# A change to a kernel

A Trainium2 kernel in Tile. Each change is traced through the code before it is run; then its result is given, and at the end why.

## The inputs

From the reference program:

~~~python
D_MODEL = 2048
BATCH = 1
SEQ = 512
DEPTH = 1
DEC_BATCH = 1
DEC_SEQ = 64
PAST_LEN = 512
CHUNK = 64
N_HEADS = 8
HEAD_DIM = 128
ATTN_W = N_HEADS * HEAD_DIM
CONV_GROUPS = 8
CONV_CH = D_MODEL - ATTN_W
CONV_WIDTH = 3
IN_COLS = 3 * ATTN_W + 3 * CONV_CH
D_FF = ((8 * D_MODEL + 3 * 256 - 1) // (3 * 256)) * 256
QBLOCK = 128
EPS = 1e-6
kernel_name = "stick_breaking_shortconv_hybrid_stream_step"
_drawn_inputs = setup_inputs
def setup_inputs(seed: int = 0) -> dict:
    key = jax.random.key(seed)
    ks = jax.random.split(key, 20)
    f32 = jnp.float32
    nrm = lambda k, shape, s: jax.random.normal(k, shape, f32) * s
    return {
        "x_prompt": nrm(ks[0], (BATCH, SEQ, D_MODEL), 1.0),
        "x_sample": nrm(ks[1], (DEC_BATCH, DEC_SEQ, D_MODEL), 1.0),
        "cache_k": nrm(ks[2], (DEPTH, DEC_BATCH, PAST_LEN, N_HEADS, HEAD_DIM), 1.0),
        "cache_v": nrm(ks[3], (DEPTH, DEC_BATCH, PAST_LEN, N_HEADS, HEAD_DIM), 1.0),
        "state_conv": nrm(ks[4], (DEPTH, DEC_BATCH, CONV_WIDTH - 1, CONV_CH), 1.0),
        "g_norm1": 1.0 + nrm(ks[5], (DEPTH, D_MODEL), 0.01),
        "w_in": nrm(ks[6], (DEPTH, D_MODEL, IN_COLS), D_MODEL ** -0.5),
        "g_q": 1.0 + nrm(ks[7], (DEPTH, HEAD_DIM), 0.01),
        "g_k": 1.0 + nrm(ks[8], (DEPTH, HEAD_DIM), 0.01),
        "conv_w": nrm(ks[9], (DEPTH, CONV_WIDTH, CONV_CH), CONV_WIDTH ** -0.5),
        "g_attn_out": 1.0 + nrm(ks[10], (DEPTH, ATTN_W), 0.01),
        "g_conv_out": 1.0 + nrm(ks[11], (DEPTH, CONV_CH), 0.01),
        "w_out": nrm(ks[12], (DEPTH, D_MODEL, D_MODEL), D_MODEL ** -0.5),
        "g_norm2": 1.0 + nrm(ks[13], (DEPTH, D_MODEL), 0.01),
        "w_gate": nrm(ks[14], (DEPTH, D_MODEL, D_FF), D_MODEL ** -0.5),
        "w_up": nrm(ks[15], (DEPTH, D_MODEL, D_FF), D_MODEL ** -0.5),
        "w_down": nrm(ks[16], (DEPTH, D_FF, D_MODEL), D_FF ** -0.5),
    }
def setup_inputs(seed=0):
    import zlib
    import numpy as np
    out = dict(_drawn_inputs(seed))
    spreads = {}
    factors = {'g_norm1': 3.739,
     'g_q': 8.0,
     'g_k': 5.404,
     'g_attn_out': 47.129,
     'g_conv_out': 43.536,
     'g_norm2': 31.593,
     'state_conv': 3.977}
    for name, (base, spread) in spreads.items():
        noise = np.random.default_rng([zlib.crc32(name.encode()), seed]).standard_normal(out[name].shape)
        drawn = base * np.exp(spread * noise) if base else spread * noise
        out[name] = __import__('jax').numpy.asarray(drawn.astype(out[name].dtype))
    for name, factor in factors.items():
        out[name] = (out[name] * factor).astype(out[name].dtype)
    return out
~~~

## The kernel

This version passes the check below. Parts that the changes do not touch are left out, as marked.

~~~python
import heapq
import math
from contextlib import ExitStack
import concourse.bass as bass
import concourse.tile as tile
from concourse import mybir
from concourse.masks import make_identity
from concourse._compat import with_exitstack
F32 = mybir.dt.float32
F32R = mybir.dt.float32r
AF = mybir.ActivationFunctionType
ALU = mybir.AluOpType
PSUM = bass.MemoryType.PSUM
P = 128
TP = 512
TS = 64
T = TP + TS
HALF = T // 2
# ... lines 19 to 23 left out
NG = 8
# ... lines 25 to 33 left out
DC = D // 256
SLOTS = 7
FORMS = 7
STD = 2
# ... lines 38 to 44 left out
def down_calls():
    done, calls, gone = [0] * DC, [], 0
    for d, a, b in DOWN:
        assert done[d] == a and b <= gone + SLOTS
        done[d] = b
        calls.append([p + SLOTS for p in range(gone, min(done)) if p + SLOTS < NFP])
        gone = min(done)
# ... lines 52 to 80 left out
):
# ... lines 82 to 93 left out
    tmp = ctx.enter_context(tc.tile_pool(name="tmp", bufs=2, side="left"))
# ... lines 95 to 98 left out
    acon = tc.alloc_tile_pool(name="acon", bufs=1, side="left")
# ... lines 100 to 138 left out
    def weight_parts(raw, hi, lo, a, b, lo_eng):
        nc.scalar.copy(out=hi[:, a:b], in_=raw[:, a:b])
# ... lines 141 to 175 left out
    def split(hi, lo, src, lo_eng=None):
        nc.scalar.copy(out=hi, in_=src)
        (lo_eng or nc.vector).tensor_tensor(out=lo, in0=src, in1=hi.bitcast(F32), op=ALU.subtract)
    def parts(name):
        t = tmp.tile([P, 2, HALF], F32R, tag="hl", name=name)
# ... lines 181 to 201 left out
    nc.vector.tensor_scalar(out=mneg, in0=m01, scalar1=-NEG, scalar2=NEG, op0=ALU.mult, op1=ALU.add)
# ... lines 203 to 207 left out
    nc.vector.tensor_scalar(out=sneg, in0=s01, scalar1=-NEG, scalar2=NEG, op0=ALU.mult, op1=ALU.add)
    ps_z = tc.alloc_tile_pool(name="ps_z", bufs=1, space=PSUM)
    def misc(name):
        return ps_z.tile([P, 512], F32, tag="misc", name=name, bufs=2)
# ... lines 212 to 224 left out
    def turn_vectors():
        ps = misc("ps_vec")
# ... lines 227 to 262 left out
    def turn_samples(c):
        k0, k1 = SCH[c]
        pss = misc(f"psx_s{c}")
# ... lines 266 to 268 left out
    def turn_x(kt, c, k, sc, pss):
# ... lines 270 to 274 left out
        elif kt < KD - 1:
            st = hpool.tile([P, T], F32, tag="st", name=f"st{kt}", bufs=7)
        else:
            st = rpool.tile([P, T], F32, tag="R", name=f"st{kt}", bufs=2)
        nc.scalar.copy(out=st[:, :TP], in_=psx)
        ks_ = kt - SCH[sc][0]
        nc.scalar.copy(out=st[:, TP:], in_=pss[:, ks_ * TS : (ks_ + 1) * TS])
        stores.append((kt, st))
        st = st.rearrange("p (i t) -> p i t", i=2)
# ... lines 284 to 291 left out
    def square(c, i):
        src = xin[c][:, i, :] if i < 4 else xsn[c]
        r = src.shape[0]
        acc = ssx[:r, i, c : c + 1]
        if i < 4 and c >= len(XCH) - 2:
            nc.vector.scalar_tensor_tensor(out=src, in0=src, scalar=1.0, in1=src, op0=ALU.mult, op1=ALU.mult,
                                           accum_out=acc)
        else:
            nc.scalar.activation(out=src, in_=src, func=AF.Square, accum_out=acc)
    LAG = 3
    stores = []
    with tc.manual_schedule(engines={mybir.EngineType.Activation, mybir.EngineType.DVE, mybir.EngineType.SP}):
# ... lines 304 to 327 left out
        for kt in range(KD + LAG):
# ... lines 329 to 338 left out
            if kt == 0:
                psg = misc("ps_g1")
# ... lines 341 to 347 left out
            if kt == 14:
                nc.scalar.copy(out=hi1[:, :1024], in_=raws[1][:, :1024])
# ... lines 350 to 365 left out
        nc.vector.tensor_scalar(out=ssr, in0=ssr, scalar1=1.0 / D, scalar2=EPS, op0=ALU.mult, op1=ALU.add)
        rst = rpool.tile([P, 5], F32, name="rst")
        nc.gpsimd.tensor_tensor(out=rst, in0=ssr, in1=nhalf, op=ALU.pow)
    def row_scale():
        psr = misc("ps_r1")
        psr2 = misc("ps_r1s")
# ... lines 372 to 378 left out
    def rsqrt_mean(dst, src, n, width, ms=None, t=None):
        if ms is None:
            ms = tmp.tile([P, HALF], F32, tag="ms", name="ms", bufs=1)[:, :width]
            t = tmp.tile([P, HALF], F32, tag="t", name="t", bufs=1)[:, :width]
        y = tmp.tile([P, HALF], F32, tag="y", name="y")[:, :width]
        nc.vector.tensor_scalar(out=ms, in0=src, scalar1=1.0 / n, scalar2=EPS, op0=ALU.mult, op1=ALU.add)
        nc.scalar.activation(out=y, in_=ms, func=AF.Ln)
        nc.scalar.activation(out=y, in_=y, func=AF.Exp, scale=-0.5)
        nc.vector.tensor_tensor(out=t, in0=y, in1=y, op=ALU.mult)
        nc.vector.scalar_tensor_tensor(out=t, in0=t, scalar=-0.5, in1=ms, op0=ALU.mult, op1=ALU.mult)
        nc.vector.scalar_tensor_tensor(out=dst, in0=t, scalar=1.5, in1=y, op0=ALU.add, op1=ALU.mult)
    def channel_sums(src_hi, src_lo, a, b, name):
        ps = misc(name)[:, : b - a]
# ... lines 392 to 421 left out
    def add_squares(acc, src, first):
        if first:
            nc.scalar.activation(out=acc, in_=src, func=AF.Square)
        else:
            sq = tmp.tile([P, HALF], F32, tag="sq", name="sqm")
            nc.scalar.activation(out=sq, in_=src, func=AF.Square)
            nc.gpsimd.tensor_tensor(out=acc, in0=acc, in1=sq, op=ALU.add)
    turns = {}
    def put_mix(g, i, src, gcol, acc, first):
        turns["mx"] = turns.get("mx", 0) + 1
        if "mx" in bt and turns["mx"] % 3 == 0:
            t = bt["mx"]
        else:
            t = tmp.tile([P, 2, HALF], F32R, tag="hl", name="mx")
        nc.scalar.activation(out=t[:, 0], in_=src, func=AF.Copy, scale=gcol)
        add_squares(acc, src, first)
# ... lines 438 to 475 left out
    def group_scale(acc, dst, rows_of):
        four = cpool.tile([P, 2, 2, HALF], F32R, tag="uc", name="sqg")
        for i, (a, b) in enumerate(HALVES):
            sh, sl = four[:, i, 0], four[:, i, 1]
            split(sh, sl, acc[:, a:b])
            yield rows_of
            ss = channel_sums(sh, sl, a, b, "ssg")
            ms, t = (tmp.tile([P, HALF], F32, tag=tag, name=tag + "g") for tag in ("r", "sq"))
            rsqrt_mean(dst[:, a:b], ss, 8 * P, HALF, ms, t)
# ... lines 485 to 517 left out
    def norm_evac(name, gcol, dst_f, dst_hi, dst_lo, first, after=None):
        E = t1.tile([P, T], F32, tag="E", name=f"E{name}", bufs=2)
        def rest(a, b, sh, sl):
# ... lines 521 to 524 left out
            r = tmp.tile([P, HALF], F32, tag="r", name="r")
# ... lines 526 to 532 left out
        def evac(ps, a, b):
            nc.vector.tensor_tensor(out=E[:, a:b], in0=ps, in1=R1[:, a:b], op=ALU.mult)
            sq = tmp.tile([P, HALF], F32, tag="sq", name="sq")
            sh, sl = parts("sq")
            nc.scalar.activation(out=sq, in_=E[:, a:b], func=AF.Square)
            split(sh, sl, sq)
            pipe.spawn(rest(a, b, sh, sl))
        return evac
    def to_tokens(src, name, dst):
        pa = misc(f"{name}a")
# ... lines 543 to 546 left out
        pb = misc(f"{name}b")
        nc.tensor.transpose(pb[:, :P], src[:, T - P : T], ident)
        nc.scalar.copy(out=dst[:, 4, :], in_=pb[:, :P])
    def softplus(dst, ps, scratch):
# ... lines 551 to 553 left out
        nc.vector.scalar_tensor_tensor(out=dst, in0=ps, scalar=0.0, in1=scratch, op0=ALU.max, op1=ALU.add)
    kw = dict(start=False, skip_group_check=True)
    def attend(h, st):
# ... lines 557 to 573 left out
        for b in (2, 1, 0):
# ... lines 575 to 582 left out
            if b == 2:
                nc.gpsimd.tensor_tensor(out=pb[2][:, P:], in0=pb[2][:, P:], in1=pb[3], op=ALU.add)
# ... lines 585 to 587 left out
            if b == 1:
                nc.gpsimd.tensor_tensor(out=pb[1][:, P:], in0=pb[1][:, P:], in1=pb[2], op=ALU.add)
# ... lines 590 to 592 left out
        zs = misc("zs")
# ... lines 594 to 597 left out
        nc.scalar.copy(out=zc, in_=zs[:, TS : TS + 320])
# ... lines 599 to 603 left out
        def weights(b):
            for i in ((2, 3) if b == 2 else (b,)):
                nc.vector.scalar_tensor_tensor(out=zb[i][:, :P], in0=zb[i][:, :P], scalar=0.0, in1=mneg,
                                               op0=ALU.min, op1=ALU.add)
# ... lines 608 to 629 left out
        po = misc("po")
# ... lines 631 to 635 left out
        nc.scalar.copy(out=o_attn[h][:, :TP], in_=po)
# ... lines 637 to 643 left out
        for b in (2, 1, 0):
            nc.gpsimd.tensor_tensor(out=sums[:, b * TS : (b + 1) * TS], in0=sums[:, (b + 1) * TS : (b + 2) * TS],
                                    in1=sp[:, (b + 1) * TS : (b + 2) * TS], op=ALU.add)
        split(sh, sl, sp)
        yield 18
        cz = misc("cz")
# ... lines 650 to 655 left out
        nc.vector.tensor_tensor(out=ws[:, TS:], in0=cz[:, :320], in1=zc, op=ALU.add)
        nc.vector.scalar_tensor_tensor(out=ws[:, 320:], in0=ws[:, 320:], scalar=0.0, in1=sneg,
                                       op0=ALU.min, op1=ALU.add)
        nc.scalar.activation(out=ws[:, TS:], in_=ws[:, TS:], func=AF.Exp)
        yield 16
        os_ = misc("os")
# ... lines 662 to 664 left out
        nc.scalar.copy(out=o_attn[h][:, TP:], in_=os_[:, TS:P])
# ... lines 666 to 677 left out
        st.update(vtok=vtok, vh=vh, vl=vl)
    def keys_cached(st, lag):
        yield lag
        kc = misc("kc")
# ... lines 682 to 684 left out
        nc.scalar.copy(out=st["kcT"], in_=kc)
    def head(h):
        st = {}
# ... lines 688 to 721 left out
    def open_b():
        pipe.flush()
        t1.release()
        bt["pool"] = bpool = tc.alloc_tile_pool(name="bpool", bufs=1, reuse_waits="tile", side="left")
# ... lines 726 to 728 left out
        bt["acc"] = acon.tile([P, T], F32, tag="ac", name="acc_c")
# ... lines 730 to 745 left out
            nc.gpsimd.tensor_copy(u[:, TP + 2 + r : TP + 3 + r], col("st", r * NG + g))
# ... lines 747 to 751 left out
    def end_u(g):
# ... lines 753 to 756 left out
        for r in (1, 2):
            nc.vector.scalar_tensor_tensor(out=c, in0=u[:, r : UW - 2 + r], scalar=col("cw", r * NG + g), in1=c,
                                           op0=ALU.mult, op1=ALU.add)
    def put_o(g, i, t):
# ... lines 761 to 765 left out
        put_mix(g, i, t, col("gc", g), bt["acc"][:, a:b], g == 0)
    def conv_group(g):
        gates = []
        def evac_gc(ps, a, b):
            t = tmp.tile([P, HALF], F32, tag="sq", name="gcr")
# ... lines 771 to 777 left out
        def evac_gb(ps, a, b):
# ... lines 779 to 782 left out
            t = tmp.tile([P, HALF], F32, tag="y", name="gbr")
# ... lines 784 to 789 left out
    CU = [x for g in range(STD, NG, 2) for x in (("u", g), ("u", g + 1), ("b", g))]
    NCU = len(CU)
    CU += [("o", d) for d in range(DC)]
    cstart = [3 * AW + CW, 3 * AW + 2 * CW, 3 * AW, 3 * AW + P]
    cfree, cregion, cst, coper = [], {}, {}, {}
    cwanted = [(n, c) for n in range(NCU) for c in range(2)] + [(n, None) for n in range(NCU, len(CU))]
    cturn = [0]
    def call_columns(gone):
        cfree.extend(gone)
        while cwanted:
# ... lines 800 to 807 left out
            if c is None:
                d = CU[n][1]
# ... lines 810 to 814 left out
            else:
                c0 = cstart[c + 2 * (CU[n][0] == "b")] + CU[n][1] * P
# ... lines 817 to 820 left out
    def conv_prepare(n, p_):
        st, tt, m = cst.setdefault(n, {"left": 7, "gone": []}), nc.vector.tensor_tensor, NP if n < NCU else NH // 2
        gone, early = st["gone"], n < NCU
# ... lines 824 to 827 left out
        at = st["at"]
        if first_sum or not early and p_ == 6:
# ... lines 830 to 833 left out
            if not early:
                tt(out=own, in0=a21, in1=a22, op=ALU.add)
            tt(out=a21, in0=a21, in1=a11, op=ALU.subtract)
            if not early:
                tt(out=a11, in0=own, in1=a11, op=ALU.subtract)
            elif p_ == 6:
                tt(out=own, in0=a21, in1=a22, op=ALU.add)
        if not early and p_ == 3:
            tt(out=at[3], in0=at[3], in1=at[6], op=ALU.subtract)
        src = at[p_]
        cturn[0] += 1
        whl = wpool.tile([P, 2, NP, P], F32R, tag=("whi", "wlo")[cturn[0] % 2], name="whl")[:, :, :m]
        coper[n, p_] = whl
        nc.scalar.copy(out=whl[:, 0], in_=src)
        if first_sum and p_ == 7:
            tt(out=at[6], in0=at[7], in1=at[4], op=ALU.add)
        tt(out=whl[:, 1], in0=src, in1=whl[:, 0].bitcast(F32), op=ALU.subtract)
        gone.append(p_)
        if early and p_ in (6, 7) and not first_sum:
            tt(out=at[5], in0=at[6], in1=st["a11"], op=ALU.add)
            tt(out=at[3], in0=st["a12"], in1=at[6], op=ALU.subtract)
        if p_ == 4 or (p_ in (2, 6, 7) and all(q in gone for q in (2, 6, 7)) if early else p_ == 3):
            c = int(p_ == 4)
            q = cregion.pop((n, c))[0]
            if n < NCU or (n, 1 - c) not in cregion:
                call_columns([q])
    ft = {}
    def conv_frames(n, p_, j):
        if n >= NCU:
            t = ft[p_][:, j]
            return t[:, 0, :], t[:, 1, :]
        if p_ in (5, 6, 7, 4):
            q = {5: 0, 6: 1, 7: 2, 4: 3}[p_]
            t = bt[q][:, j] if q else xt[j][:, 0, 1]
            return t[:, 0, :], t[:, 1, :]
        return x_two(2 * j + (p_ > 1), int(p_ == 3))
    def conv_multiply(ps, n, p_, start):
        whl, m = coper.pop((n, p_)), NP if n < NCU else NH // 2
        for j in range(m):
            xh, xl = conv_frames(n, p_, j)
            for q, (w_, x_) in enumerate(((0, xh), (1, xh), (0, xl))):
                mm(ps, whl[:, w_, j, :], x_, start=(start and j == 0 and q == 0), stop=(j == m - 1 and q == 2),
                   skip_group_check=True)
            pipe.tick()
    def conv_run(n, p_):
        st, (kind, g) = cst[n], CU[n]
        def kept(tag):
            t = tmp.tile([P, HALF], F32, tag=tag, name="part", bufs=None if tag == "r" else 1)
            nc.scalar.copy(out=t, in_=st["y"])
            return t
        def done(c, i, ps, part=None):
            a, b = HALVES[i]
            tag = {(0, 0): "sq", (1, 1): "y"}.get((c, i), "r") if kind == "u" else "y"
            if kind == "o":
                x = x2(2 * g + c)[:, a:b]
                if part is None:
                    nc.scalar.copy(out=x, in_=ps)
                else:
                    nc.vector.tensor_tensor(out=x, in0=ps, in1=part, op=ALU.add)
                return
            t = st[c, i] = tmp.tile([P, HALF], F32, tag=tag, name="cv")
            if part is not None:
                nc.vector.tensor_tensor(out=t, in0=ps, in1=part, op=ALU.add)
                ps = t
            nc.vector.tensor_tensor(out=t, in0=ps, in1=R1[:, a:b], op=ALU.mult)
            if kind == "b":
                put_o(g + c, i, t)
            elif (1 - c, i) in st:
                if i:
                    begin_u(g)
                put_u(a, b, st[0, i], st[1, i])
        if p_ == 1:
            st["y"] = ps_pj.tile([P, HALF], F32, tag="pj", name="psy")
            conv_multiply(st["y"], n, 1, True)
            st["p1"] = kept("r" if n == NCU else "ms")
        elif p_ == 2:
            x = (misc("psx3") if n == NCU else ps_z.tile([P, 512], F32, tag="z0", name="psx2"))[:, :HALF]
            conv_multiply(x, n, 2, True)
            done(0, 0, x, st["p1"])
        elif p_ == 6:
            conv_multiply(st["y"], n, 6, False)
            st["u2"] = kept("r" if n == NCU + 1 else "t")
# ... lines 916 to 927 stand in the diff
            if kind == "u":
                end_u(g)
        st["left"] -= 1
        if not st["left"]:
            del cst[n]
    def load_forms(tile_, at, f):
        ft[f] = tile_[:, at : at + NH // 2]
        nc.sync.dma_start(out=ft[f].bitcast(F32), in_=form_dram[f - 1].rearrange("j f p t -> p j f t"))
    def open_out():
        xpool.release()
        bt["y"] = ypool = tc.alloc_tile_pool(name="ypool", bufs=1, reuse_waits="tile", side="right")
        x2t.extend(ypool.tile([P, 2, T], F32, tag=f"y{j}", name=f"x2_{j}") for j in range(NP))
        bt["m"] = tc.alloc_tile_pool(name="mpool", bufs=1, reuse_waits="tile", side="right")
        bt["mc"] = bt["m"].tile([P, 2, NG, 2, HALF], F32R, name="mixc")
        bt["R"] = rpool.tile([P, T], F32, tag="R", name="R_c", bufs=2)
        pipe.spawn(load_rest())
        pipe.spawn(state_out())
        pipe.spawn(group_scale(bt["acc"], bt["R"], 7), 7 * 28)
    def load_rest():
        for i in range(2):
            yield 80
            nc.sync.dma_start(out=bt["mc"][:, i].bitcast(F32), in_=mix_dram[i].rearrange("k f p t -> p k f t"))
    def add_x(d):
        nc.gpsimd.dma_start(out=x2t[d], in_=xt_dram[2 * d : 2 * d + 2].rearrange("k p t -> p k t"), accum_op=ALU.add)
    def state_out():
        yield 6
        pst = misc("ps_state")
        nc.tensor.transpose(pst[:32, :P], cstate.rearrange("p a r g -> p (a r g)"), ident)
        cst = rpool.tile([32, P], F32, name="cst")
        nc.scalar.copy(out=cst, in_=pst[:32, :P])
        nc.sync.dma_start(out=conv_prompt[0, 0].rearrange("r (g c) -> (r g) c", c=P), in_=cst[:16, :])
        nc.sync.dma_start(out=conv_sample[0, 0].rearrange("r (g c) -> (r g) c", c=P), in_=cst[16:, :])
    x2t = []
    def x2(kt):
        return x2t[kt // 2][:, kt % 2, :]
    for g in range(STD):
        conv_group(g)
    for j in range(NP):
        nc.sync.dma_start(out=xt[j][:, 0, 1].bitcast(F32), in_=xs_dram[0, j].rearrange("f p t -> p f t"))
    pipe.flush()
# ... lines 968 to 974 stand in the diff
            corder += [(n, 5), (n + 1, 5), (n, 4), (n, 3), (n + 1, 4), (n + 1, 3)]
        elif n == NCU + 1:
            pass
        elif n == NCU + 2:
# ... lines 979 to 985 stand in the diff
    begin = [(), (3, 4), (5,), (6, 7), (8,), (), (9,), (10, 11), (12,)]
    turn_mode = ExitStack()
    for k_, (n, p_) in enumerate(corder):
        if (n, p_) == (NCU - 1, 1):
            turn_mode.enter_context(tc.manual_schedule(engines={mybir.EngineType.SP}))
        if k_ == len(begin) - 1:
            start_mode.close()
        conv_run(n, p_)
        for q in begin[k_] if k_ < len(begin) else range(k_ + 4, min(k_ + 5, len(corder))):
            conv_prepare(*corder[q])
        if n == NCU - 1 and p_ in (6, 7, 4):
            q = {6: 1, 7: 2, 4: 3}[p_]
            t = bt["pool"].tile([P, NH, 2, HALF], F32R, tag=f"t{q}", name=f"forms{q}")
            for at, f in enumerate({1: (1, 2), 2: (6, 7), 3: (5, 3)}[q]):
                load_forms(t, 4 * at, f)
            if p_ == 7:
# ... lines 1002 to 1008 stand in the diff
        if k_ == len(corder) - 4:
            split_weight(nc.vector)
    turn_mode.close()
    ypool, mpool, mc, R_c = (bt[n] for n in ("y", "m", "mc", "R"))
    def out_proj(two, R, after=None):
        for c in range(D // 256):
            whi, wlo = next_weight()
            for j in range(2):
                kt = 2 * c + j
                for i, (a, b) in enumerate(HALVES):
                    ps = ps_pj.tile([P, HALF], F32, tag="pj", name="pjo")
                    product(ps, whi, wlo, slice(j * P, (j + 1) * P), two, 8, i)
                    t = tmp.tile([P, HALF], F32, tag="r", name="po")
                    nc.vector.tensor_tensor(out=t, in0=ps, in1=R[:, a:b], op=ALU.mult)
                    nc.vector.tensor_tensor(out=x2(kt)[:, a:b], in0=t, in1=x2(kt)[:, a:b], op=ALU.add)
                if after:
                    after(kt)
    pipe.flush()
    bt["pool"].release()
    cpool.release()
    apool.release()
    acon.release()
    h2pool = tc.alloc_tile_pool(name="h2pool", bufs=1, reuse_waits="tile", side="left")
    SB = 2 * FORMS
    h2s = [h2pool.tile([P, n * SB, HALF], F32R, tag=f"s{n}", name=f"h2_s{n}") for n in (2, 1)]
    h2z = h2pool.tile([P, 3 * KD - 3 * SB, HALF], F32R, tag="z", name="h2_z")
    places = [h2s[0][:, q, :] for q in range(2 * SB)] + [h2z[:, q, :] for q in range(6)]
    places += [h2s[1][:, q, :] for q in range(SB)]
    h2a = [(places[2 * k], places[2 * k + 1]) for k in range(KD)]
    b22s = [(places[2 * k], places[2 * k + 1]) for k in range(KD, KD + NP)]
    b12pool = tc.alloc_tile_pool(name="b12pool", bufs=1, reuse_waits="tile", side="left")
    b12h = b12pool.tile([P, NP, HALF], F32R, name="b12h")
    b12l = b12pool.tile([P, NP, HALF], F32R, name="b12l")
    acc2t = b12pool.tile([P, 2, HALF], F32, tag="acc2", name="acc2")
    acc2 = [acc2t[:, i, :] for i in range(2)]
    def h2(kt, i):
        if i == 0:
            return h2a[kt]
        return b22s[kt // 2] if kt % 2 else (b12h[:, kt // 2, :], b12l[:, kt // 2, :])
    def after_b2(kt):
        for i, (a, b) in enumerate(HALVES):
            hi, lo = h2(kt, i)
            src = x2(kt)[:, a:b]
            nc.scalar.activation(out=hi, in_=src, func=AF.Copy, scale=col("g2", kt))
            nc.vector.scalar_tensor_tensor(out=lo, in0=src, scalar=col("g2", kt), in1=hi.bitcast(F32),
                                           op0=ALU.mult, op1=ALU.subtract)
            if kt == 0:
                nc.scalar.activation(out=acc2[i], in_=src, func=AF.Square)
            else:
                sq = tmp.tile([P, HALF], F32, tag="sq", name="sq2")
                nc.scalar.activation(out=sq, in_=src, func=AF.Square)
                nc.gpsimd.tensor_tensor(out=acc2[i], in0=acc2[i], in1=sq, op=ALU.add)
        if kt % 4 == 3:
            m = kt // 4
            for k in (4 * m, 4 * m + 2):
                nc.sync.dma_start(out=x2_dram[k : k + 2].rearrange("k p t -> p k t"), in_=x2t[k // 2])
    out_proj(lambda k, i: (mc[:, i, k, 0, :], mc[:, i, k, 1, :]), R_c, after_b2)
    R2 = rpool.tile([P, T], F32, tag="R", name="R2", bufs=2)
    parts2 = []
    for i in range(2):
        sh, sl = parts("sq2")
        split(sh, sl, acc2[i])
        parts2.append((sh, sl))
    def row_scale2():
        for i, (a, b) in enumerate(HALVES):
            ss = channel_sums(*parts2[i], a, b, "ss2")
            rsqrt_mean(R2[:, a:b], ss, D, HALF)
    mpool.release()
    tpool = tc.alloc_tile_pool(name="tpool", bufs=1, reuse_waits="tile", side="right")
    t12 = tpool.tile([P, 2, NP - 1, 2, HALF], F32R, name="t12")
    t12z = tpool.tile([P, 2, 2, HALF], F32R, tag="t12z", name="t12z")
    t34 = []
    def frame_sum(p_, j, f):
        q = {5: 0, 6: 1, 7: 0, 4: 1}[p_]
        return t34[j][:, q, f, :] if p_ in (7, 4) else t12[:, q, j, f, :] if j < NP - 1 else t12z[:, q, f, :]
    turn = [0]
    def ps_tile(name):
        turn[0] += 1
        if turn[0] % 2:
            return ps_pj.tile([P, HALF], F32, tag="pj", name=name)
        return ps_z.tile([P, 512], F32, tag=f"z{turn[0] // 2 % 3}", name=name)[:, :HALF]
    def frame_sums():
        for j in range(NP):
            ev, od = x2(2 * j), x2(2 * j + 1)
            ge, go = col("g2", 2 * j), col("g2", 2 * j + 1)
            b11 = tmp.tile([P, HALF], F32, tag="ms", name="b11", bufs=1)
            b22 = tmp.tile([P, HALF], F32, tag="t", name="b22", bufs=1)
# ... lines 1096 to 1112 left out
    stage0 = [lambda: tmp.tile([P, 2, HALF], F32R, tag="hl", name="form"),
              lambda: rpool.tile([P, 2, HALF], F32R, tag="R", name="form_R", bufs=2),
              lambda: tmp.tile([P, 2, HALF], F32R, tag="hl", name="form"),
              lambda: b12pool.tile([P, 2, HALF], F32R, tag="acc2", name="form_b")]
    def put_form(fp, n, src):
        if fp == NFP - 1 and n > 3:
            t = spare.pop(0)()
        elif fp == 0 and stage0:
            t = stage0.pop(0)()
        else:
            t = tmp.tile([P, 2, HALF], F32R, tag="hl", name="form")
# ... lines 1124 to 1146 left out
            del hid[fp]
        if fp == NFP - 1 and (c, i) in ((0, 1), (1, 0)):
            if i:
                pipe.spawn(last_forms())
            return
        if (c, i) != (0, 1):
            put_form(fp, {(0, 0): 1, (1, 0): 2, (1, 1): 3}[c, i], h[c, i])
        if "t1" not in h and (0, 0) in h and (0, 1) in h:
            h["t1"] = h[0, 0]
            both(h[0, 1], h[0, 0], h["t1"])
            put_form(fp, 5, h["t1"])
        if "t2" not in h and "t1" in h and (1, 1) in h:
            both(h[0, 1], h[1, 1], h[0, 1])
            put_form(fp, 7, h[0, 1])
            h["t2"] = h[1, 1]
            both(h[1, 1], h["t1"], h["t2"])
            put_form(fp, 6, h["t2"])
        if "t2" in h and (1, 0) in h:
            both(h[1, 0], h["t2"], h[1, 0])
            put_form(fp, 4, h[1, 0])
            del hid[fp]
    def finish(kind, fp, c, i, ps, part=None):
        a, b = HALVES[i]
        if kind == "gate":
            s = gates[c, i] = tmp.tile([P, HALF], F32, tag="r" if i else "y", name="gs")
        else:
            s = tmp.tile([P, HALF], F32, tag="sq", name="ut") if c == i else h2pool.tile([P, HALF], F32, tag="hx", name="ux", bufs=2)
        if part is None:
            nc.vector.tensor_tensor(out=s, in0=ps, in1=R2[:, a:b], op=ALU.mult)
        else:
            nc.vector.tensor_tensor(out=s, in0=ps, in1=part, op=ALU.add)
            nc.vector.tensor_tensor(out=s, in0=s, in1=R2[:, a:b], op=ALU.mult)
        if kind == "gate":
            nc.scalar.activation(out=s, in_=s, func=AF.Silu)
            return
        nc.vector.tensor_tensor(out=s, in0=s, in1=gates.pop((c, i)), op=ALU.mult)
        hid.setdefault(fp, {})[c, i] = s
        put_forms(fp, c, i)
    def wide(kind, hold=None):
        pss = {}
        for kk in range(2):
            whi, wlo = next_weight()
            for i, j in ((1, 0), (1, 1), (0, 0), (0, 1)):
                if kk == 0:
                    pss[j, i] = ps_tile("pw")
                for k in range(8):
                    xh, xl = h2(8 * kk + k, i)
                    for n, (w_, x_) in enumerate(((whi, xh), (wlo, xh), (whi, xl))):
                        mm(pss[j, i], w_[:, k, j * P : (j + 1) * P], x_,
                           start=(kk == 0 and k == 0 and n == 0), stop=(kk == 1 and k == 7 and n == 2))
                    pipe.tick()
                if kk == 1:
                    finish(kind, 0, j, i, pss[j, i])
            if hold and kk == 0:
                hold()
    region = {}
    free = []
    wanted = [(0, 0), (1, 0), (0, 1), (1, 1)] + [(n, c) for n in range(2, NGU) for c in range(2)]
    wanted += [(n, None) for n in range(NGU, len(UNITS))]
    def room(n, c):
        if c is not None:
            return [h for h in free if h == ("AB"[c], n % 2)]
        if UNITS[n][3] <= 4:
            lone = [h for h in free if (h[0], 1 - h[1]) not in free]
            return (lone or free)[-1:]
        both = [[(t, 0), (t, 1)] for t in "AB" if (t, 0) in free and (t, 1) in free]
        return both[0] if both else []
    hold = []
    def load_columns(gone=(), one=False):
        free.extend(gone)
        while wanted and room(*wanted[0]) and (one or not hold):
            n, c = wanted.pop(0)
            one = False
            kind, i, a, m = UNITS[n]
            w = {"gate": w_gate, "up": w_up, "down": w_down}[kind]
            halves = room(n, c)
            for h in halves:
                free.remove(h)
            t = raw_tile[halves[0][0]]
            t = t[:, halves[0][1], :] if len(halves) == 1 else t.rearrange("p h e -> p (h e)")
# ... lines 1227 to 1233 stand in the diff
                region[n, 0], region[n, 1] = (v[:, :, :, 0, :], halves), (v[:, :, :, 1, :], ())
            else:
                region[n, c] = t.rearrange("p (j s c) -> p j s c", s=2, c=P), halves
    pipe.spawn(frame_sums(), 20)
    wide("gate", row_scale2)
    load_columns([("A", 0)])
    wide("up", lambda: load_columns([("A", 1)]))
    pipe.flush()
    b12pool.release()
    w2pool = tc.alloc_tile_pool(name="w2pool", bufs=1, reuse_waits="tile", side="left")
    raw_tile["B"] = w2pool.tile([P, 2, 2048], F32, name="raw_b")
    load_columns([("B", 0), ("B", 1)])
    slots = {}
    def frames(n, p_):
        kind, _, a, m = UNITS[n]
        if kind == "down":
            return [(slots[a + j][p_ - 1][:, 0, :], slots[a + j][p_ - 1][:, 1, :]) for j in range(m)]
        if p_ < 3:
            return h2a[p_ - 1 :: 2]
        if p_ == 3:
            return b22s
        return [(frame_sum(p_, j, 0), frame_sum(p_, j, 1)) for j in range(m)]
    NU = len(UNITS)
    order = [(0, 1), (0, 2), (1, 1), (1, 2), (0, 6), (0, 7), (0, 5), (0, 3), (0, 4), (1, 6), (1, 7), (1, 5)]
    for n in range(1, NU):
        if n == NGU - 2:
            order += [(n + 1, 1), (n + 1, 2), (n, 3), (n + 1, 6), (n + 1, 7), (n + 1, 5), (n, 4)]
            continue
        if n == NGU - 1:
            order += [(n, 3), (n, 4), (n + 1, 1), (n + 1, 2), (n + 1, 6), (n + 1, 7), (n + 1, 5)]
            continue
        if n + 1 < NU:
            order.append((n + 1, 1))
        order += [(n, 3), (n, 4)] if n + 1 < NU else [(n, 4), (n, 3)]
        if n + 1 < NU:
            order += [(n + 1, p_) for p_ in (2, 6, 7, 5)]
    unit = {}
    operand = {}
    slot_turn = [0]
    def weight_sums(n):
        st, m, tt = unit[n], UNITS[n][3], nc.vector.tensor_tensor
        st["a21"], st["a22"] = (region[n, 1][0][:, :, q, :] for q in range(2))
        st["s1"] = w2pool.tile([P, NP, P], F32, tag="s1", name="s1")[:, :m]
        tt(out=st["s1"], in0=st["a21"], in1=st["a22"], op=ALU.add)
        yield
        tt(out=st["a21"], in0=st["a21"], in1=st["a11"], op=ALU.subtract)
        yield
        tt(out=st["a11"], in0=st["s1"], in1=st["a11"], op=ALU.subtract)
        yield 6
        tt(out=st["a12"], in0=st["a12"], in1=st["a11"], op=ALU.subtract)
        yield 3
    summing = []
    def prepare(n, p_):
        st = unit.setdefault(n, {"summed": -1})
        m = UNITS[n][3]
        if p_ == 1:
            st["a11"], st["a12"] = (region[n, 0][0][:, :, q, :] for q in range(2))
        if p_ == 6:
            while st["summed"] != 6:
                one_sum(n)
        if p_ == 3:
            while st["summed"] != 3:
                one_sum(n)
        src = {1: "a11", 2: "a12", 3: "a12", 4: "a22", 5: "s1", 6: "a11", 7: "a21"}[p_]
        slot_turn[0] += 1
        whl = wpool.tile([P, 2, NP, P], F32R, tag=("whi", "wlo")[slot_turn[0] % 2], name="whl")[:, :, :m]
        split(whl[:, 0], whl[:, 1], st[src])
        operand[n, p_] = whl
        if n >= NGU:
            if p_ == 1:
                summing.append(n)
            if summing and p_ != 2:
                k = summing[0]
                if unit[k]["summed"] != 6 or p_ == 6:
                    one_sum(k)
                if unit[k]["summed"] == 3:
                    summing.pop(0)
        if p_ in (3, 4):
            st["gone"] = st.get("gone", 0) + 1
            if n < NGU:
                load_columns(region.pop((n, p_ - 3))[1])
            elif st["gone"] == 2:
                load_columns(region.pop((n, 0))[1])
    def one_sum(n):
        st = unit[n]
# ... lines 1319 to 1328 left out
    def run(n, p_):
        st = unit[n]
        kind, fp = UNITS[n][:2]
        def kept(tag):
            t = tmp.tile([P, HALF], F32, tag=tag, name="part", bufs=1)
            nc.scalar.copy(out=t, in_=st["y"])
            return t
        def done(c, i, ps, part=None):
            if kind != "down":
                finish(kind, fp, c, i, ps, part)
            elif n in last:
                store_y(n, c, i)
        def add(c, i, ps, part=None):
            if kind != "down":
                return
            if n in first:
                if part is not None:
                    nc.vector.tensor_tensor(out=acc[fp, c, i], in0=ps, in1=part, op=ALU.add)
                else:
                    nc.scalar.copy(out=acc[fp, c, i], in_=ps)
                return
            if ps is not None:
                nc.vector.tensor_tensor(out=acc[fp, c, i], in0=ps, in1=acc[fp, c, i], op=ALU.add)
            if part is not None:
                nc.gpsimd.tensor_tensor(out=acc[fp, c, i], in0=acc[fp, c, i], in1=part, op=ALU.add)
# ... lines 1354 to 1356 left out
        if p_ == 1:
            st["y"] = ps_pj.tile([P, HALF], F32, tag="pj", name="psy")
            multiply(st["y"], n, 1, True)
            st["p1"] = kept("ms")
        elif p_ == 2:
            x = ps_z.tile([P, 512], F32, tag="z0", name="psx2")[:, :HALF]
            multiply(x, n, 2, True)
            add(0, 0, x, st["p1"])
            done(0, 0, x, st["p1"])
        elif p_ == 6:
            multiply(st["y"], n, 6, False)
            st["u2"] = kept("ms" if n == NGU - 1 else "t")
            if later:
                add(1, 0, None, st["u2"])
        elif p_ == 7:
            st["w"] = ps_z.tile([P, 512], F32, tag=f"z{n % 2 + 1}", name="psw")[:, :HALF]
            multiply(st["w"], n, 7, True)
            if later:
                add(1, 1, st["w"])
        elif p_ == 5:
            multiply(st["y"], n, 5, False)
            u4 = kept("acc")
            add(1, 1, None if later else st["w"], u4)
            done(1, 1, st["w"], u4)
        elif p_ == 3:
            multiply(st["y"], n, 3, False)
            add(0, 1, st["y"])
            done(0, 1, st["y"])
        else:
            multiply(st["w"], n, 4, False)
            add(1, 0, st["w"], None if later else st["u2"])
            done(1, 0, st["w"], st["u2"])
# ... lines 1389 to 1394 left out
    acc = {}
    both, one = {}, {}
    down = {}
    def take_blocks(d):
# ... lines 1399 to 1403 left out
        elif d < 3:
            t = down["t"] if d == 1 else ypool.tile([P, 4, HALF], F32, tag=f"y{NP - 1}", name=f"acc{d}")
            two = [t[:, 0:2, :], t[:, 2:4, :]]
        elif d < 6:
            four = [pool.tile([P, HALF], F32, tag=tag, name=f"acc{d}", bufs=2)
                    for pool, tag in (((tmp, "y"), (tmp, "r")) if d == 4 else ((tmp, "sq"), (h2pool, "hx")))
                    for _ in range(2)]
            for q, ap in enumerate(four):
                acc[d, q // 2, q % 2] = ap
            return
        else:
            pool, tag = (tmp, "hl") if d == 6 else (rpool, "R")
            two = [pool.tile([P, 2, HALF], F32, tag=tag, name=f"acc{d}", bufs=2) for _ in range(2)]
        for c, t in enumerate(two):
            both[d, c] = t
            for i in range(2):
                acc[d, c, i] = t[:, i, :]
# ... lines 1421 to 1429 left out
    def add_residual(d):
        for c in range(2):
            for i, (a, b) in enumerate(HALVES):
                nc.gpsimd.dma_start(out=acc[d, c, i], in_=x2_dram[2 * d + c][:, a:b], accum_op=ALU.add)
# ... lines 1434 to 1445 left out
        slots[p] = [t[:, 2 * f : 2 * f + 2, :] for f in range(FORMS)]
        nc.sync.dma_start(out=t.bitcast(F32), in_=hid_dram[p].rearrange("f p t -> p f t"))
    def store_y(n, c, i):
        d = UNITS[n][1]
        src, cs, f0 = acc[d, c, i], slice((2 * d + c) * P, (2 * d + c + 1) * P), HALVES[i][0]
# ... lines 1451 to 1463 left out
        elif (d, c) in one:
            rest = both[d, c].rearrange("p i t -> p (i t)")[:, 2 * P : 2 * P + 2 * r], 2 * P
        one[d, c] = i
        def work():
            yield 4 if quick else 9
            po = misc("pot")[:, : 3 * P]
# ... lines 1470 to 1476 left out
            nc.scalar.copy(out=ob, in_=po[:, : 2 * P].rearrange("p (i c) -> p i c", c=P))
            if rest:
                obs = down["pool"].tile([2 * r, P], F32, tag="obs", name="obs", bufs=4)
                nc.scalar.copy(out=obs[:nr], in_=po[:nr, 2 * P :])
# ... lines 1481 to 1497 left out
    for k_, (n, p_) in enumerate(order):
# ... lines 1499 to 1506 left out
        for p in turned.get((n, p_), ()):
# ... lines 1508 to 1522 left out
        if p_ == 2:
            for d in residual.get(n, ()):
# ... lines 1525 to 1558 left out
~~~

## The check

Each version is built for the chip and then run in the instruction-level simulator with its race detector on. The run must end, and the outputs must be finite and agree with the reference within bounds. A version can fail by a data race, a semaphore race, a deadlock, NaN or inf, wrong values, a read of memory that it has not written, or a refusal by the build. The simulator fills memory that was never written with NaN and refuses most reads of bytes that still belong to an earlier tile. Tile gives a tile its slot at its first write; tiles of one tag take their slots in the order in which the code first writes them, while other ready work may be reordered; a deadlock over slots is found when the kernel is built. The race detector takes semaphore waits and drains, with what follows from them, as order. Queue order serves between TensorE's matmuls and transposes, except in the row-tile case below; on another engine it does not order a compute instruction's write after an earlier compute instruction's read, whatever the distance. It also counts as data races, when nothing orders them, two engines on one PSUM bank and 32-partition quadrant, reads included; two matmuls from different row tiles of one tiling mode into one bank and quadrant; and two Pool instructions in which different Q7 cores both read or both write the same 16 partitions, the cores being counted from each operand's start partition. A wait on an engine's compute instruction covers its earlier compute instructions. Most reads of SBUF or PSUM bytes last written under another tensor's name are refused, padding included.

## Change 1, to the kernel above

~~~diff
--- before.py
+++ after.py
@@ -916,12 +916,20 @@
         elif p_ == 7:
             st["w"] = ps_z.tile([P, 512], F32, tag=f"z{n % 2 + 1}", name="psw")[:, :HALF]
             conv_multiply(st["w"], n, 7, True)
+        elif p_ == 5 and n == 0:
+            x = misc("psx5")[:, :HALF]
+            conv_multiply(x, n, 5, True)
+            st["p5"] = tmp.tile([P, HALF], F32, tag="sq", name="part5")
+            nc.scalar.copy(out=st["p5"], in_=x)
+            u4 = tmp.tile([P, HALF], F32, tag="acc", name="part", bufs=1)
+            nc.gpsimd.tensor_tensor(out=u4, in0=st["p5"], in1=st["u2"], op=ALU.add)
+            done(1, 1, st["w"], u4)
         elif p_ == 5:
             conv_multiply(st["y"], n, 5, False)
             done(1, 1, st["w"], kept("acc"))
         elif p_ == 3:
             conv_multiply(st["y"], n, 3, False)
-            done(0, 1, st["y"])
+            done(0, 1, st["y"], st.get("p5"))
         else:
             conv_multiply(st["w"], n, 4, False)
             done(1, 0, st["w"], st["u2"])
@@ -968,7 +976,7 @@
     open_units()
     corder = [(0, 1), (0, 2), (1, 1), (1, 2), (0, 7), (0, 6), (0, 5), (0, 3), (0, 4), (1, 6), (1, 7), (1, 5)]
     for n in range(2, len(CU)):
-        if n == NCU - 1:
+        if n in (NCU - 1, len(CU) - 1):
             corder += [(n, 1), (n - 1, 3), (n - 1, 4), (n, 6), (n, 7), (n, 5), (n, 2), (n, 4), (n, 3)]
         elif n == NCU:
             corder += [(n + q, p_) for a in ((1, 2), (6, 7)) for q in range(2) for p_ in a]
@@ -979,7 +987,6 @@
             corder += [(n, p_) for p_ in (1, 2, 6, 7, 5)]
         else:
             corder += [(n, 1), (n - 1, 3), (n - 1, 4), (n, 2), (n, 6), (n, 7), (n, 5)]
-    corder += [(len(CU) - 1, 3), (len(CU) - 1, 4)]
     start_mode = ExitStack()
     start_mode.enter_context(tc.manual_schedule(engines={mybir.EngineType.Activation, mybir.EngineType.DVE}))
     conv_prepare(1, 1)
@@ -1002,7 +1009,7 @@
                 load_forms(apool.tile([P, NH // 2, 2, HALF], F32R, tag="oa", name="forms0"), 0, 4)
         if (n, p_) == (NCU - 1, 3):
             open_out()
-        if n >= NCU and p_ == (3 if n < NCU + 2 else 4):
+        if n >= NCU and p_ == (3 if n < NCU + 2 or n == len(CU) - 1 else 4):
             add_x(n - NCU)
         if k_ in (len(corder) - 10, len(corder) - 5):
             load_weight()
@@ -1227,7 +1234,8 @@
             wide_ = P if c is not None else 2 * P
             c0 = 2 * i * P + (c or 0) * P
             t = t[:, : 2 * m * wide_]
-            nc.sync.dma_start(out=t.rearrange("p (k e) -> p k e", e=wide_),
+            (nc.scalar if n < 2 and c == 1 else nc.sync).dma_start(
+                              out=t.rearrange("p (k e) -> p k e", e=wide_),
                               in_=w[2 * a * P : 2 * (a + m) * P, c0 : c0 + wide_].rearrange("(k p) c -> p k c", p=P))
             if c is None:
                 v = t.rearrange("p (j s h c) -> p j s h c", s=2, h=2, c=P)
~~~

### Trace

1. The hunks in order.
   - Hunk 1: unit n=0's p_==5 leaves `st["y"]` for a `misc` bank. It is copied to a new `tmp` tile of tag "sq", summed with `st["u2"]` on Pool into tag "acc", and added again at p_==3.
   - Hunks 2 and 3: the last conv unit takes the order (1),(n-1,3),(n-1,4),(6),(7),(5),(2),(4),(3), and the trailing `corder +=` goes.
   - Hunk 4: `add_x` for the last unit moves from p_ 4 to p_ 3.
   - Hunk 5: for units n<2 with c==1, the weight DMA is issued from `nc.scalar`.

2. Arithmetic of hunk 1. Before, `st["y"]` accumulates p1, p6, p5, p3. `u2` is p1+p6, and the (1,1) part is p1+p6+p5. After, x holds p5 alone with `start=True`, and u4 = p5+u2 is the same sum. At p_==3, y holds p1+p6+p3 and `st.get("p5")` supplies p5. For n≠0, `get` returns None and the old path stands. The values agree.

3. Operand legality. `nc.scalar.copy(out=st["p5"], in_=x)` reads PSUM and writes SBUF. The Pool add takes "sq" and "t" tiles, both in SBUF, so the PSUM ban for GpSimd in the Trainium skill's PSUM page is respected. At p_==3, `tensor_tensor(out=t, in0=ps, in1=part)` has one PSUM input. `u2` is written at (0,6) under tag "t", before (0,5). All are legal.

4. PSUM for x. `misc` has `bufs=2` and x is one bank with one reader, the copy. It frees once that copy is done. The question is whether that copy can run, which rests on its destination slot.

5. Slots of tag "sq". `tmp` is opened with `bufs=2`, and `tmp.tile([P, HALF], F32, tag="sq", name="part5")` gives no other count, so two slots exist. In `done`, `tag = {(0, 0): "sq", (1, 1): "y"}.get((c, i), "r") if kind == "u" else "y"`. CU begins ("u",2),("u",3),("b",2), so n=0 and n=1 are both kind "u".
   Trips of `corder`:
   - k=0 is (0,1): the part takes "ms".
   - k=1 is (0,2): `done(0, 0, x, st["p1"])` writes `cv` of n=0 into an "sq" slot.
   - k=2 is (1,1): "ms" again.
   - k=3 is (1,2): `done(0, 0, ...)` writes `cv` of n=1 into the other "sq" slot.
   - k=4 is (0,7): no "sq".
   - k=5 is (0,6): `kept("t")`.
   - k=6 is (0,5): "part5" asks for a third "sq".

6. When does either slot come free? `st[0,0]` of n=0 is used by `put_u(a, b, st[0, i], st[1, i])`, called only under `elif (1 - c, i) in st`. At (0,2), (1,0) is not in `st`, so that call does not happen there. For i=0 the partner (1,0) is made by `done(1, 0, st["w"], st["u2"])` in the p_==4 branch, at k=8. The body of `put_u` is left out, but it is handed this tile as the u product's operand, so the release of the n=0 tile follows k=8. The n=1 tile is released only after (1,4), which comes later still. Slots of one tag are first written in code order, so part5's write is third and must await one of those releases.

7. Can k=8 run without part5? Its chain:
   - `conv_multiply(st["w"], n, 4, False)` accumulates into the bank of `st["w"]`.
   - `done(1, 1, st["w"], u4)` at k=6 reads `st["w"]` before that in the code, so the p4 matmuls must wait for this read. The reverse would also alter the value.
   - That read has `in1=part`, which is u4.
   - u4 is written by the Pool add whose `in0=st["p5"]`.
   - `st["p5"]` is written by the scalar copy that waits for the "sq" slot.

   So: copy waits for the release of n=0's `cv`; that waits for `put_u` at (0,4); that waits for (1,0), hence for the p4 product; that waits for `done(1,1)`; that waits for u4; that waits for the copy. The chain closes on itself through the slot wait and data dependencies alone.

8. Could other ready work break it? The second slot's holder, n=1's `cv(0,0)`, needs (1,4). That comes after k=8 in `corder`, and its own p_ 6 and 5 need `tmp` slots behind n=0: `kept("t")` for n=1 needs the single "t" slot, whose n=0 tile `u2` is last read at (0,4). So it cannot free first. Moreover `start_mode` puts Activation and DVE under `manual_schedule` until k_ == 8, so ACT holds the copy's place in line. No path opens.

9. Was the old code free of this? There p5 stayed in `st["y"]`, and u4 came from `kept("acc")`, a different tag with one slot, so "sq" held only the two `cv` tiles. The added third tile is what exceeds the count.

10. Remaining places, briefly.
   - Last unit n=16: with NCU=9 and DC=8, len(CU)=17. (15,3) and (15,4) are still issued and each of the seven products of n=16 occurs once. p_==2 uses `st["p1"]` kept in "ms", and p_==4 before p_==3 is sound because w and y are separate banks. For "o", `done` writes into x2 directly.
   - `add_x(n - NCU)` at p_==3 is then after all four results of that unit.
   - The scalar DMA: the Trainium skill's DMA page says ACT issues HWDGE copies, and this one neither casts nor accumulates, so it is legal.

11. Forecast: the "sq" cycle arises whatever the order of other work, and should be found while the kernel is built, before any simulated instruction. No other place shows a fault.

Verdict before the run: it deadlocks (chance of passing: 4 in 100).

### Result

The version deadlocked.

~~~text
DeadlockException: Deadlock detected!
Tile part5_6360 (needed by I-6361, InstTensorCopy from kernel.py::923) is waiting for a slot of tag 'sq' of pool 'tmp' (bufs=2); all of that tag's slots are held by cv_6202, cv_6271.
If the tiles on a line above must be live at the same time, raise bufs= for their tag or give some of them another tag.
  line 1563, in kernel: with _tile.TileContext(nc) as tc:
~~~

## Trying a fix

Steps 5 to 8 found it: `part5_6360`, written by the copy I-6361, is the third tile of tag 'sq' (bufs=2), behind `cv_6202` and `cv_6271` of units 0 and 1. The repair must give it a slot that is free by (0, 5).

~~~diff
--- before.py
+++ after.py
@@ -920,5 +920,5 @@
             x = misc("psx5")[:, :HALF]
             conv_multiply(x, n, 5, True)
-            st["p5"] = tmp.tile([P, HALF], F32, tag="sq", name="part5")
+            st["p5"] = tmp.tile([P, HALF], F32, tag="ms", name="part5", bufs=1)
             nc.scalar.copy(out=st["p5"], in_=x)
             u4 = tmp.tile([P, HALF], F32, tag="acc", name="part", bufs=1)
~~~

Tag 'ms' already has one slot of this shape. Unit 1's `p1` leaves it at (1, 2), `part5` is last read at (0, 3), and the next `p1` comes at (2, 1), so the wait closes on nothing and no space is added. The `misc` bank needs only the copy. The risk is a left-out user of 'ms' or `misc`, or a second fault in the new tail order or the scalar-queue loads; both look sound. Chance of passing: 87 in 100.

The patched version passed the check.

The run confirms that `part5` in "ms" ends the deadlock and that the check finds no second fault behind it; the patched version was not run on a chip. The patch cures the fault and keeps every part of the change. It adds two slot orders: `part5` waits for the read of unit 1's `p1` at (1, 2), and unit 2's `p1` waits for the read of `part5` at (0, 3). Each read stands earlier in `corder` than the write that waits for it. Neither the moved `add_x` nor the scalar-queue loads were tested alone.

## Why change 1 failed

A tile waits for its slot at its first write, so where all slots of its tag are held at that write, at least one holder must be able to finish without the new tile. Here `bufs=2` of `tmp` gives two slots, and neither holder could finish without `part5`. Before the change, the p5 product stayed in the bank of `st["y"]` and its sum went to "acc", so units 0 and 1 had no third "sq" tile.

On a chip. The build stops while the instructions are being ordered, so no program exists and nothing reaches a chip.

The trace in hindsight. Steps 5 to 8 decided it, and they hold: the third request for "sq" at (0, 5), and the loop from `put_u` at (0, 4) back through u4 to the waiting copy. Step 6 rests on the left-out body of `put_u`; the message confirms that two `cv` tiles still held the slots. The patched version differs from the failing one only in the tag and the `bufs=1` of `part5`, so its pass bears out steps 3 and 10 in the simulator: the Pool add, the new order of the last unit, the moved `add_x` and the scalar-queue DMA all stay in it.

To carry over. When a change adds a tile to an existing tag, count the tiles of that tag still live at its first write. If they fill every slot, check that at least one of them can be released without the new tile, and follow PSUM accumulation, later products and the slots of other tags when doing so.
